# Start-up modulation blocks: matmul orientation, PSUM layout, and the PE/ACT/DVE handshake around the first norm

A Trainium2 kernel in raw Bass, reviewed for correctness before it was run.

## The reference

~~~python
import math
import jax
import jax.numpy as jnp
from jax import lax
import numpy as np
D_MODEL = 1024
BATCH = 1
SEQ = 512
DEPTH = 2
GRID_W = 64
CTX_LEN = 256
N_EVEN = (DEPTH + 1) // 2
N_ODD = DEPTH // 2
FOURIER_GROUPS = 4
FOURIER_DIM = 128
FOURIER_WIDTH = FOURIER_GROUPS * FOURIER_DIM
NA_HEADS = 8
NA_HEAD_DIM = 64
NA_WIDTH = NA_HEADS * NA_HEAD_DIM
NA_KH_MAX = 8
NA_KW = 16
AB_IN = FOURIER_WIDTH + 3 * NA_WIDTH
AB_OUT = FOURIER_WIDTH + NA_WIDTH
DIFF_HEADS = 8
DIFF_HEAD_DIM = 64
DIFF_V_DIM = 2 * DIFF_HEAD_DIM
DIFF_QK_WIDTH = DIFF_HEADS * 2 * DIFF_HEAD_DIM
DIFF_V_WIDTH = DIFF_HEADS * DIFF_V_DIM
ROPE_THETA = 10000.0
Q_BLOCK = 128
MLP_HIDDEN = 4 * D_MODEL
NORM_EPS = 1e-6
SUBLN_EPS = 1e-5
NEG_INF = -1e30
kernel_name = 'hybrid_fourier_natten_diffattn_dit'
def rms_norm(x, g, eps=NORM_EPS):
    xf = x.astype(jnp.float32)
    y = xf * lax.rsqrt(jnp.mean(xf * xf, axis=-1, keepdims=True) + eps)
    return (y * g.astype(jnp.float32)).astype(x.dtype)
def modulate(x, g, shift, scale):
    return rms_norm(x, g) * (1.0 + scale) + shift
def squared_relu_mlp(h, w_in, w_out):
    return jnp.square(jax.nn.relu(h @ w_in)) @ w_out
def to_heads(t, n_heads):
    b, l, _ = t.shape
    return t.reshape(b, l, n_heads, -1).transpose(0, 2, 1, 3)
def dense_attention(q, k, v):
    s = jnp.einsum('bhqd,bhkd->bhqk', q, k).astype(jnp.float32) * (q.shape[-1] ** -0.5)
    p = jax.nn.softmax(s, axis=-1).astype(v.dtype)
    return jnp.einsum('bhqk,bhkd->bhqd', p, v)
def fourier_mix(f):
    b, l, _ = f.shape
    z = f.reshape(b, l, FOURIER_GROUPS, FOURIER_DIM).astype(jnp.float32)
    y = jnp.fft.fft2(z, axes=(1, 3), norm='ortho').real
    return y.reshape(b, l, FOURIER_WIDTH).astype(f.dtype)
def neighbourhood_attention(q, k, v, kc, vc, rpb):
    b, n, _ = q.shape
    h, d, w = NA_HEADS, NA_HEAD_DIM, GRID_W
    rows_n = n // w
    kh = min(NA_KH_MAX, rows_n)
    def grid(t):
        return t.reshape(b, rows_n, w, h, d).transpose(0, 3, 1, 2, 4)
    qg = grid(q) * (d ** -0.5)
    kg, vg = grid(k), grid(v)
    kch, vch = to_heads(kc, h), to_heads(vc, h)
    r = jnp.arange(rows_n)
    col = jnp.arange(w)
    row_start = jnp.clip(r - kh // 2, 0, rows_n - kh)
    key_rows = row_start[:, None] + jnp.arange(kh)
    k_win = kg[:, :, key_rows]
    v_win = vg[:, :, key_rows]
    col_start = jnp.clip(col - NA_KW // 2, 0, w - NA_KW)
    in_win = (col[None, :] >= col_start[:, None]) & (col[None, :] < col_start[:, None] + NA_KW)
    dr = key_rows - r[:, None] + (NA_KH_MAX - 1)
    dc = jnp.clip(col[None, :] - col[:, None], -(NA_KW - 1), NA_KW - 1) + (NA_KW - 1)
    bias = rpb[:, dr[:, None, :, None], dc[None, :, None, :]].astype(jnp.float32)
    s_win = jnp.einsum('bhrqd,bhrjkd->bhrqjk', qg, k_win).astype(jnp.float32) + bias
    s_win = jnp.where(in_win[:, None, :], s_win, NEG_INF)
    s_ctx = jnp.einsum('bhrqd,bhkd->bhrqk', qg, kch).astype(jnp.float32)
    s = jnp.concatenate([s_win.reshape(b, h, rows_n, w, kh * w), s_ctx], axis=-1)
    p = jax.nn.softmax(s, axis=-1).astype(v.dtype)
    p_win = p[..., :kh * w].reshape(b, h, rows_n, w, kh, w)
    p_ctx = p[..., kh * w:]
    o = (jnp.einsum('bhrqjk,bhrjkd->bhrqd', p_win, v_win)
         + jnp.einsum('bhrqk,bhkd->bhrqd', p_ctx, vch))
    return o.transpose(0, 2, 3, 1, 4).reshape(b, n, NA_WIDTH)
def fourier_na_mixer(hl, hc, w_in, w_out, rpb, with_ctx_out):
    splits = [FOURIER_WIDTH, FOURIER_WIDTH + NA_WIDTH, FOURIER_WIDTH + 2 * NA_WIDTH]
    fl, ql, kl, vl = jnp.split(hl @ w_in, splits, axis=-1)
    fc, qc, kc, vc = jnp.split(hc @ w_in, splits, axis=-1)
    yl = jnp.concatenate([fourier_mix(fl), neighbourhood_attention(ql, kl, vl, kc, vc, rpb)], axis=-1) @ w_out
    if not with_ctx_out:
        return yl, None
    oc = dense_attention(to_heads(qc, NA_HEADS), to_heads(kc, NA_HEADS), to_heads(vc, NA_HEADS))
    oc = oc.transpose(0, 2, 1, 3).reshape(hc.shape[0], hc.shape[1], NA_WIDTH)
    yc = jnp.concatenate([fourier_mix(fc), oc], axis=-1) @ w_out
    return yl, yc
def axial_rope(t, rows, cols):
    half = t.shape[-1] // 2
    nf = half // 2
    inv_freq = ROPE_THETA ** (-jnp.arange(nf, dtype=jnp.float32) / nf)
    def rotate(u, pos):
        ang = pos.astype(jnp.float32)[:, None] * inv_freq
        cos = jnp.cos(ang)[:, None, None, :]
        sin = jnp.sin(ang)[:, None, None, :]
        u = u.astype(jnp.float32)
        u1, u2 = u[..., :nf], u[..., nf:]
        return jnp.concatenate([u1 * cos - u2 * sin, u1 * sin + u2 * cos], axis=-1)
    out = jnp.concatenate([rotate(t[..., :half], rows), rotate(t[..., half:], cols)], axis=-1)
    return out.astype(t.dtype)
def diff_attn_core(q, k, v, lam):
    s = jnp.einsum('bhiqd,bhikd->bhiqk', q, k).astype(jnp.float32) * (q.shape[-1] ** -0.5)
    p = jax.nn.softmax(s, axis=-1)
    a = (p[:, :, 0] - lam * p[:, :, 1]).astype(v.dtype)
    return jnp.einsum('bhqk,bhkd->bhqd', a, v)
def diff_attention_mixer(hl, hc, w_qkv, w_out, lq1, lk1, lq2, lk2, subln_g, lam_init, rows, cols, with_ctx_out):
    h, d, dv = DIFF_HEADS, DIFF_HEAD_DIM, DIFF_V_DIM
    def project(x_):
        b_, l_, _ = x_.shape
        q, k, v = jnp.split(x_ @ w_qkv, [DIFF_QK_WIDTH, 2 * DIFF_QK_WIDTH], axis=-1)
        return q.reshape(b_, l_, h, 2, d), k.reshape(b_, l_, h, 2, d), v.reshape(b_, l_, h, dv)
    ql, kl, vl = project(hl)
    qc, kc, vc = project(hc)
    ql, kl = axial_rope(ql, rows, cols), axial_rope(kl, rows, cols)
    lam = (jnp.exp(jnp.sum((lq1 * lk1).astype(jnp.float32)))
           - jnp.exp(jnp.sum((lq2 * lk2).astype(jnp.float32))) + lam_init)
    kc_h = kc.transpose(0, 2, 3, 1, 4)
    vc_h = vc.transpose(0, 2, 1, 3)
    k_all = jnp.concatenate([kc_h, kl.transpose(0, 2, 3, 1, 4)], axis=3)
    v_all = jnp.concatenate([vc_h, vl.transpose(0, 2, 1, 3)], axis=2)
    b, n = hl.shape[0], hl.shape[1]
    nb = n // Q_BLOCK
    q_blocks = ql.reshape(b, nb, Q_BLOCK, h, 2, d).transpose(1, 0, 3, 4, 2, 5)
    ol = lax.map(lambda qb: diff_attn_core(qb, k_all, v_all, lam), q_blocks)
    ol = ol.transpose(1, 0, 3, 2, 4).reshape(b, n, h, dv)
    def head_out(o):
        o = rms_norm(o, subln_g, SUBLN_EPS) * (1.0 - lam_init)
        return o.reshape(o.shape[0], o.shape[1], DIFF_V_WIDTH) @ w_out
    yl = head_out(ol)
    if not with_ctx_out:
        return yl, None
    oc = diff_attn_core(qc.transpose(0, 2, 3, 1, 4), kc_h, vc_h, lam).transpose(0, 2, 1, 3)
    return yl, head_out(oc)
def setup_inputs(seed: int = 0) -> dict:
    key = jax.random.key(seed)
    ks = jax.random.split(key, 22)
    D = D_MODEL
    def nrm(k, shape, scale):
        return jax.random.normal(k, shape, jnp.float32) * scale
    return {
        'x': nrm(ks[0], (BATCH, SEQ, D), 1.0),
        'c': nrm(ks[1], (BATCH, D), 1.0),
        'ctx': nrm(ks[2], (BATCH, CTX_LEN, D), 1.0),
        'c_ctx': nrm(ks[3], (D,), 1.0),
        'w_mod': nrm(ks[4], (DEPTH, D, 6 * D), 0.5 * D ** -0.5),
        'b_mod': nrm(ks[5], (DEPTH, 6 * D), 0.02),
        'norm_mix_g': 1.0 + nrm(ks[6], (DEPTH, D), 0.02),
        'norm_mlp_g': 1.0 + nrm(ks[7], (DEPTH, D), 0.02),
        'w_mlp_in': nrm(ks[8], (DEPTH, D, MLP_HIDDEN), D ** -0.5),
        'w_mlp_out': nrm(ks[9], (DEPTH, MLP_HIDDEN, D), MLP_HIDDEN ** -0.5),
        'w_in_ab': nrm(ks[10], (N_EVEN, D, AB_IN), D ** -0.5),
        'w_out_ab': nrm(ks[11], (N_EVEN, AB_OUT, D), AB_OUT ** -0.5),
        'na_rpb': nrm(ks[12], (N_EVEN, NA_HEADS, 2 * NA_KH_MAX - 1, 2 * NA_KW - 1), 0.1),
        'w_qkv_diff': nrm(ks[13], (N_ODD, D, 2 * DIFF_QK_WIDTH + DIFF_V_WIDTH), D ** -0.5),
        'w_out_diff': nrm(ks[14], (N_ODD, DIFF_V_WIDTH, D), DIFF_V_WIDTH ** -0.5),
        'diff_lq1': nrm(ks[15], (N_ODD, DIFF_HEAD_DIM), 0.1),
        'diff_lk1': nrm(ks[16], (N_ODD, DIFF_HEAD_DIM), 0.1),
        'diff_lq2': nrm(ks[17], (N_ODD, DIFF_HEAD_DIM), 0.1),
        'diff_lk2': nrm(ks[18], (N_ODD, DIFF_HEAD_DIM), 0.1),
        'diff_subln_g': 1.0 + nrm(ks[19], (N_ODD, DIFF_V_DIM), 0.02),
        'final_norm_g': 1.0 + nrm(ks[20], (D,), 0.02),
    }
def reference(x, c, ctx, c_ctx, w_mod, b_mod, norm_mix_g, norm_mlp_g, w_mlp_in, w_mlp_out,
              w_in_ab, w_out_ab, na_rpb, w_qkv_diff, w_out_diff, diff_lq1, diff_lk1, diff_lq2, diff_lk2,
              diff_subln_g, final_norm_g):
    n = x.shape[1]
    t = jnp.arange(n)
    rows, cols = t // GRID_W, t % GRID_W
    c_act = jax.nn.silu(c)
    cc_act = jax.nn.silu(c_ctx)
    xl, xc = x, ctx
    for i in range(DEPTH):
        last = i == DEPTH - 1
        ml = jnp.split((c_act @ w_mod[i] + b_mod[i])[:, None, :], 6, axis=-1)
        mc = jnp.split(cc_act @ w_mod[i] + b_mod[i], 6, axis=-1)
        hl = modulate(xl, norm_mix_g[i], ml[0], ml[1])
        hc = modulate(xc, norm_mix_g[i], mc[0], mc[1])
        j = i // 2
        if i % 2 == 0:
            yl, yc = fourier_na_mixer(hl, hc, w_in_ab[j], w_out_ab[j], na_rpb[j], not last)
        else:
            lam_init = 0.8 - 0.6 * math.exp(-0.3 * i)
            yl, yc = diff_attention_mixer(hl, hc, w_qkv_diff[j], w_out_diff[j], diff_lq1[j], diff_lk1[j],
                                          diff_lq2[j], diff_lk2[j], diff_subln_g[j], lam_init,
                                          rows, cols, not last)
        xl = xl + ml[2] * yl
        xl = xl + ml[5] * squared_relu_mlp(modulate(xl, norm_mlp_g[i], ml[3], ml[4]), w_mlp_in[i], w_mlp_out[i])
        if not last:
            xc = xc + mc[2] * yc
            xc = xc + mc[5] * squared_relu_mlp(modulate(xc, norm_mlp_g[i], mc[3], mc[4]), w_mlp_in[i], w_mlp_out[i])
    return rms_norm(xl, final_norm_g)
_drawn_inputs = setup_inputs
def setup_inputs(seed=0):
    import zlib
    import numpy as np
    out = dict(_drawn_inputs(seed))
    spreads = {}
    factors = {'norm_mix_g': 8.0,
     'norm_mlp_g': 4.524,
     'na_rpb': 8.0,
     'diff_lq1': 6.785,
     'diff_lk1': 8.0,
     'diff_lq2': 7.208,
     'diff_lk2': 200.0,
     'diff_subln_g': 200.0,
     'final_norm_g': 25.963}
    for name, (base, spread) in spreads.items():
        noise = np.random.default_rng([zlib.crc32(name.encode()), seed]).standard_normal(out[name].shape)
        drawn = base * np.exp(spread * noise) if base else spread * noise
        out[name] = jnp.asarray(drawn.astype(out[name].dtype))
    for name, factor in factors.items():
        out[name] = (out[name] * factor).astype(out[name].dtype)
    return out
~~~

## The kernel before

This version passed the check below.

Parts that the change does not touch are left out, as marked.

~~~python
from contextlib import ExitStack, contextmanager
import numpy as np
import concourse.bass as bass
from concourse import mybir
F32 = mybir.dt.float32
F32R = mybir.dt.float32r
ALU = mybir.AluOpType
ACT = mybir.ActivationFunctionType
AX = mybir.AxisListType
P = 128
D = 1024
KT = D // P
LAT, CTX = 512, 256
TOK = LAT + CTX
NT = TOK // P
ROWS, COLS = 8, 64
HEADS, HD = 8, 64
HID_BLOCKS = 4
EPS, SUB_EPS = 1e-6, 1e-5
LAM_INIT = 0.8 - 0.6 * float(np.exp(-0.3))
NEG = -1e30
STAGES = [("f", 4), ("q0", 4), ("k0", 4), ("dft", 5), ("v0", 4), ("out0", 8), ("mlp0", 64),
          ("k1", 8), ("q1", 8), ("v1", 8), ("out1", 8), ("mlp1", 64)]
FIRST, UNITS = {}, 0
# ... lines 25 to 27 left out
SLOTS = 4
AHEAD = 3
WINDOW = [0, 64, 192, 256]
VARIANT = [0, 1, 1, 2]
START = [0, 2, 1, 3]
RING = 4
# ... lines 34 to 42 left out
MOD_AT = [range(0, 3), range(3, 6), range(6, 8), ()]
PROBS = 3
class Steps:
    def __init__(self, eng, sem):
        self.eng, self.sem, self.n = eng, sem, 0
    def wait(self, ins):
        ins.then_inc(self.sem, 1)
        self.n = self.n + 1
# ... lines 51 to 58 left out
def build(nc, t):
    ctx = ExitStack()
    with ctx:
# ... lines 62 to 172 left out
        k1_at = rest + size(HEADS, LAT)
        sq_at = [rest + size(i + 1, LAT) for i in range(HEADS - 1)] + [k1_at + size(TOK)]
        osq = [at(f"osq{i}", [P, LAT], F32, sq_at[i]) for i in range(HEADS)]
        oneh = at("oneh", [P, HEADS, HEADS], F32, k1_at + size(TOK) + size(LAT))
        selh = at("selh", [HEADS, HEADS, P], F32, k1_at + size(6, TOK))
        v1_at = rest + size(HEADS, LAT + TOK)
        sub_r = at("sub_r", [P, 2, LAT], F32, v1_at)
        sub_x = at("sub_x", [P, 2, LAT], F32, v1_at + size(2, LAT))
        ps = ctx.enter_context(nc.psum_tensor("ps", [P, 8, 512], F32))
        def sem(name):
            return ctx.enter_context(nc.semaphore(name))
        consts_in = sem("consts_in")
        x_in = sem("x_in")
        xr_in = sem("xr_in")
        table_in = sem("table_in")
        shift_in = sem("shift_in")
        oneh_in = sem("oneh_in")
        hi_made = sem("hi_made")
        lo_made = sem("lo_made")
        unit_done = sem("unit_done")
        mod_used = sem("mod_used")
        mod_summed = sem("mod_summed")
        mod_rows = sem("mod_rows")
        mod_done = sem("mod_done")
        exp_c = sem("exp_c")
        cact_ok = sem("cact_ok")
        half_summed = sem("half_summed")
        half_out = sem("half_out")
        half_turned = sem("half_turned")
        ones_ok = sem("ones_ok")
        lam_mm = sem("lam_mm")
        lam_exp = sem("lam_exp")
        lam_ok = sem("lam_ok")
        relu_made = sem("relu_made")
        relu_used = sem("relu_used")
        hid_made = sem("hid_made")
        x_added = sem("x_added")
        first_done = sem("first_done")
        first_added = sem("first_added")
        first_t = sem("first_t")
        sq_made = sem("sq_made")
        sq_summed = sem("sq_summed")
        norm_sum = sem("norm_sum")
        norm_sqrt = sem("norm_sqrt")
        norm_diag = sem("norm_diag")
        norm_rows = sem("norm_rows")
        t_made = sem("t_made")
        aff_made = sem("aff_made")
        hh_made = sem("hh_made")
        h_made = sem("h_made")
        out_made = sem("out_made")
        out_stored = sem("out_stored")
        dsteps = sem("dsteps")
        f_hi_s = sem("f_hi_s")
        f_out = sem("f_out")
        qk_out = sem("qk_out")
# ... lines 229 to 305 left out
        V_BANK = [0, 1, 2, 3, 6, 7]
        NORM_TOK = [TOK, TOK, TOK, LAT, LAT]
        PAIRS = LAT // 256
        def parts(n):
            return [(xl, 0, slice(0, LAT))] + ([(xc, 1, slice(LAT, TOK))] if n == TOK else [])
        ADDED = {1: 0, 2: 32, 3: 40, 4: 72}
# ... lines 312 to 320 left out
        def _(sp):
# ... lines 322 to 335 left out
            for n, m in enumerate(START):
                if n == 3:
                    sp.wait_ge(half_summed, 1)
                for j in range(2):
                    sl = slice(4 * j, 4 * j + 4)
                    sp.dma_start(big[:, n % 3, sl], t["w_mod"][m][:, sl]).then_inc(big_in[n % 3][j], 16)
                if n == 1:
                    sp.dma_start(xl[:], t["x"]).then_inc(x_in, 16)
# ... lines 344 to 407 left out
        def _(pool):
# ... lines 409 to 412 left out
            def lows(first, last):
                for u in range(first + AHEAD, last + AHEAD):
                    low(u, u % SLOTS)
            def norm(i):
                pool.wait_ge(h_made, KT * i + 1)
                for k in range(1, KT):
# ... lines 419 to 517 left out
        def _(act):
            def high(u, s, n):
# ... lines 520 to 522 left out
                else:
                    act.wait_ge(unit_done, u - (SLOTS - 1))
                nc.scalar.activation(w_hi[:, s], raw[:, s], ACT.Copy).then_inc(hi_made, 1)
            def high_u(u):
                high(u, u % SLOTS, 16 * (u // SLOTS + 1))
# ... lines 528 to 532 left out
                if m >= 2:
                    act.wait_ge(sq_summed, 6 * i + m - 1)
                elif i:
                    act.wait_ge(sqp_summed[1], 2 * i)
                for x, _, cols in parts(NORM_TOK[i]):
                    ins = nc.scalar.activation(tmp_b[:, m % 2, cols], x[:, m], ACT.Square)
                ins.then_inc(sq_made, 1)
            def squares_part(i, m, j):
                x, _, cols, tok = part(i, j)
                if i and j == 0:
                    act.wait_ge(first_added, 2 * (i - 1) + m - 5)
                elif i:
                    act.wait_ge(x_added, ADDED[i] + m + 1)
                act.wait_ge(sq_summed, 6 * i + m - 1)
                nc.scalar.activation(tmp_b[:, m % 2, tok], x[:, m, cols], ACT.Square).then_inc(sqp_made[j], 1)
            def norm_root(i, j):
                c = slice(part(i, j)[3].start // P, part(i, j)[3].stop // P)
                act.wait_ge(norm_sum, 2 * i + j + 1)
                nc.scalar.activation(stat[:, 40 + c.start:40 + c.stop], ps[:, 6 + j, 0:width(c)],
                                     ACT.Sqrt, bias=eps_c[:, 0:1], scale=1.0 / D).then_inc(norm_sqrt, 1)
            def tail(i):
                squares_part(i, 6, 0)
                squares_part(i, 7, 0)
                squares_part(i, 6, 1)
                norm_root(i, 0)
                squares_part(i, 7, 1)
                norm_root(i, 1)
            def norm(i, before_4=None):
                n = NORM_TOK[i]
                for k in range(KT):
                    if k == 0:
                        for j in range(2):
                            _, v, _, tok = part(i, j)
                            act.wait_ge(first_t if j == 0 else t_made, i + 1 if j == 0 else KT * i + 1)
                            ins = nc.scalar.activation(tmp_b[:, 0, tok], tmp_a[:, 0, tok], ACT.Identity,
                                                       scale=gs[:, i, v, 0:1], bias=gate(i // 2, 3 * (i % 2), v, 0))
                        ins.then_inc(aff_made, 1)
                        continue
                    if k == 4 and before_4:
                        before_4()
                    act.wait_ge(t_made, KT * i + k + 1)
                    if k >= 2:
                        act.wait_ge(h_made, KT * i + k - 1)
                    for _, v, cols in parts(n):
                        ins = nc.scalar.activation(tmp_b[:, k % 2, cols], tmp_a[:, k % 2, cols], ACT.Identity,
                                                   scale=gs[:, i, v, k:k + 1],
                                                   bias=gate(i // 2, 3 * (i % 2), v, k))
                    ins.then_inc(aff_made, 1)
            def mlp(layer):
                u0 = FIRST[f"mlp{layer}"]
                def blk(b, last):
                    for i in range(16):
                        u = u0 + i
                        if not (last and (i == 15 or layer == 1 and i + AHEAD >= 16)):
                            high_b(u + AHEAD, b)
                        if i < 8:
                            act.wait_ge(unit_done, u + 16 * b + 1)
                            a = ha(layer, b, i)
                            if i >= 2:
                                act.wait_ge(relu_used, a - 1)
                            for bank, c0, n in both[:2 - layer]:
                                ins = nc.scalar.activation(tmp_a[:, i % 2, c0:c0 + n],
                                                           ps[:, 2 * (u % 2) + bank, 0:n], ACT.Relu)
                            ins.then_inc(relu_made, 1)
                        elif last and i < 14:
                            squares(2 + 2 * layer, i - 8)
                    if last:
                        tail(2 + 2 * layer)
                with act.Fori(0, HID_BLOCKS - 1) as b:
                    blk(b, False)
                blk(HID_BLOCKS - 1, True)
            act.wait_ge(consts_in, 16 * 7)
            nc.scalar.activation(ctmp[:], cond[:], ACT.Exp, scale=-1.0).then_inc(exp_c, 1)
            act.wait_ge(lam_mm, 1)
            nc.scalar.activation(lam_t[:, 2:4], ps[:, 6, 0:2], ACT.Exp).then_inc(lam_exp, 1)
            def half_rows(m):
                act.wait_ge(half_summed, m + 1)
                if m >= 2:
                    act.wait_ge(half_turned, m - 1)
                nc.scalar.activation(mod_acc[0:2, m % 2], ps[0:2, m % 2], ACT.Copy).then_inc(half_out, 1)
            half_rows(0)
            half_rows(1)
            act.wait_ge(x_in, 32)
            for m in range(6):
                squares(0, m)
            for m in (6, 7):
                for j in range(2):
                    squares_part(0, m, j)
            norm_root(0, 0)
            norm_root(0, 1)
            high_u(0)
            high_u(1)
            norm(0, lambda: (half_rows(2), half_rows(3)))
            high_u(2)
            for i in range(4):
                u = FIRST["f"] + i
                high_u(u + AHEAD)
                act.wait_ge(unit_done, u + 1)
                for bank, c0, n in both:
                    ins = nc.scalar.activation(f_hi[:, i, c0:c0 + n], ps[:, 2 * (u % 2) + bank, 0:n], ACT.Copy)
                ins.then_inc(f_hi_s, 1)
            act.wait_ge(table_in, 16)
            nc.scalar.activation(dft_hi[:], dft_raw[:], ACT.Copy).then_inc(dft_hi_s, 1)
            for name, dst, scale in (("q0", q0, -1.0 / 8), ("k0", k0, 1.0)):
                for i in range(4):
                    u = FIRST[name] + i
                    high_u(u + AHEAD)
                    act.wait_ge(unit_done, u + 1)
                    for bank, c0, n in both:
                        ins = nc.scalar.activation(dst[:, i, c0:c0 + n], ps[:, 2 * (u % 2) + bank, 0:n],
                                                   ACT.Copy, scale=scale)
                    ins.then_inc(qk_out, 1)
            act.wait_ge(dft_lo_s, 1)
            for n in range(2 * NT):
                act.wait_ge(u_mm, n + 1)
                nc.scalar.activation(u_hi[:, n // 2, 2 * (n % 2):2 * (n % 2) + 2].rearrange("p g c -> p (g c)"),
                                     ps[:, V_BANK[n % 6]], ACT.Copy).then_inc(u_hi_s, 1)
            for i in range(5):
                high_u(FIRST["dft"] + i + AHEAD)
            for g in range(4):
                act.wait_ge(unit_done, FIRST["dft"] + 4)
                nc.scalar.activation(y_hi[:, g, 0:LAT], ps[:, g], ACT.Copy).then_inc(y_hi_s, 1)
            for g in range(2):
                act.wait_ge(unit_done, FIRST["dft"] + 5)
                nc.scalar.activation(y_hi[:, 2 * g:2 * g + 2, LAT:TOK],
                                     ps[:, 6 + g].rearrange("p (g c) -> p g c", g=2), ACT.Copy).then_inc(y_hi_s, 1)
            for i in range(4):
                high_u(FIRST["v0"] + i + AHEAD)
            def swaps(h):
# ... lines 662 to 664 left out
                nc.scalar.activation(q2b[o:o + 64, h % 2], q2a[e:e + 64, h % 2].bitcast(F32),
                                     ACT.Copy).then_inc(js, 1)
            def p_high(n):
                c = 4 if n % NT < 4 else 2
# ... lines 669 to 671 left out
                nc.scalar.activation(pt0[:, n % 2, 0:c, 0:P], ps[:, 3 + n % 2, 0:128 * c].rearrange("p (c q) -> p c q", c=c),
                                     ACT.Copy).then_inc(th_made, 1)
            def bias_high(h, v):
                if h:
                    act.wait_ge(s_made, 6 * h - 2)
                act.wait_ge(bias_ok, h + 1)
                nc.scalar.activation(bias_hi[v][:], bias[:, h % 2, v], ACT.Copy).then_inc(bh_made, 1)
            def out_half(r):
                h, j, e = r // 3, r % 3, 64 * (r // 3 % 2)
# ... lines 681 to 683 left out
                nc.scalar.activation(osum[e:e + 64, h % 2, 256 * j:256 * j + 256].rearrange("p (t q) -> p t q", q=P),
                                     pv_ps[64:128, 2 * j:2 * j + 2, 0:P], ACT.Copy).then_inc(oc_made, 1)
            def out_high(r):
                h, j, e = r // 3, r % 3, 64 * (r // 3 % 2)
                act.wait_ge(od_made, r + 1)
                sl = slice(256 * j, 256 * j + 256)
                nc.scalar.activation(o0_hi[e:e + 64, h // 2, sl], osum[e:e + 64, h % 2, sl], ACT.Copy).then_inc(oh_made, 1)
            act.wait_ge(mod_done, 10)
            nc.scalar.activation(ident_r[:], ident[:], ACT.Copy).then_inc(ident_ok, 1)
            for v in range(3):
                bias_high(0, v)
            act.wait_ge(unit_done, FIRST["out0"])
            for n in range(NT):
                nc.scalar.activation(v0[:, n, :, 0:HD], ps[:, V_BANK[n]].rearrange("p (h d) -> p h d", d=HD),
                                     ACT.Copy).then_inc(v0_hi_s, 1)
                if n == 1:
                    swaps(0)
# ... lines 701 to 733 left out
            for i in range(16):
                u = FIRST["k1"] + i
                high_u(u + AHEAD)
                if i < 8:
                    act.wait_ge(unit_done, u + 1)
                    nc.scalar.activation(k1[:, i, LAT:TOK], ps[:, 2 * (u % 2) + 1, 0:CTX], ACT.Copy).then_inc(kc_out, 1)
            def keys_high1(h, i):
                e = 64 * i
                if h >= 2 and i == 0:
                    act.wait_ge(s1, 8 * (h - 1))
                nc.scalar.activation(ak2[h % 2][i][e:e + 64], k1[e:e + 64, h], ACT.Copy).then_inc(kh1, 1)
            def swaps1(h, i):
                e, o, a, b = 64 * i, 64 - 64 * i, aq2a[h % 2][i], aq2b[h % 2][i]
                act.wait_ge(jl1, 2 * h + i + 1)
                nc.scalar.activation(a[o:o + 64], b[e:e + 64].bitcast(F32), ACT.Copy)
                nc.scalar.activation(b[o:o + 64], a[e:e + 64].bitcast(F32), ACT.Copy).then_inc(js1, 1)
            for j in range(2):
                for i in range(4):
# ... lines 752 to 760 left out
                for n in range(NT):
                    nc.scalar.activation(v1[:, n, 512 * j:512 * j + 512], ps[:, V_BANK[n]], ACT.Copy).then_inc(v1_out, 1)
            def p_high1(n):
                act.wait_ge(tr1, n + 1)
# ... lines 765 to 770 left out
            def out_copy(m):
                act.wait_ge(pv1, m + 1)
                nc.scalar.activation(o_raw[:, m // 2, 256 * (m % 2):256 * (m % 2) + 256], ps[:, 6 + m % 2, 0:256],
                                     ACT.Copy).then_inc(o1, 1)
            def exps(n, i):
                act.wait_ge(m1, 2 * n + i + 1)
# ... lines 777 to 823 left out
        def _(dve):
            st = Steps(dve, dsteps)
            V = nc.vector
# ... lines 827 to 846 left out
            def extract(m):
# ... lines 848 to 850 left out
                for v in range(2):
                    ins = tt(acc[:, v], ps[:, 4 + v].rearrange("p (c q) -> p c q", c=4), idb, op=ALU.mult)
                    ins.then_inc(dsteps, 1)
                    st.n = st.n + 1
                dve.wait_ge(dsteps, st.n)
                st.wait(V.tensor_reduce(modr[:], acc, AX.X, ALU.add))
                one = bass.ds(m, 1)
                for v in range(2):
                    ins = tt(mods[:, one, v, :], modr[:, v:v + 1, :], b_mod[:, one, :], op=ALU.add)
                ins.then_inc(mod_done, 1)
            def scales(i):
                m = 12 * (i // 2) + 2 * (1 + 3 * (i % 2))
                dve.wait_ge(mod_done, m + 2)
                for v in range(2):
                    ins = V.scalar_tensor_tensor(out=gs[:, i, v].rearrange("p (a b) -> p a b", a=2),
                                                 in0=mods[:, m:m + 2, v, :], scalar=1.0,
                                                 in1=gains[:, i].rearrange("p (a b) -> p a b", a=2),
                                                 op0=ALU.add, op1=ALU.mult)
                st.wait(ins)
            def sum_squares(i, m):
                n = NORM_TOK[i]
# ... lines 872 to 874 left out
                else:
                    dve.wait_ge(sq_summed, 6 * i + m)
                    tt(ssum[:, 0:n], ssum[:, 0:n], tmp_b[:, m % 2, 0:n], op=ALU.add).then_inc(sq_summed, 1)
            def sum_part(i, m, j):
                tok = part(i, j)[3]
                dve.wait_ge(sqp_made[j], 2 * i + m - 5)
                dve.wait_ge(sq_summed, 6 * i + 6)
                if m == 7:
                    dve.wait_ge(sqp_summed[j], 2 * i + 1)
                tt(ssum[:, tok], ssum[:, tok], tmp_b[:, m % 2, tok], op=ALU.add).then_inc(sqp_summed[j], 1)
            def norm_root(i, j):
                c0, c1 = part(i, j)[3].start // P, part(i, j)[3].stop // P
                dve.wait_ge(norm_sqrt, 2 * i + j + 1)
                st.wait(V.reciprocal(stat[:, 48 + c0:48 + c1], stat[:, 40 + c0:40 + c1]))
                for c in range(c0, c1):
                    ins = V.tensor_scalar(diag[:, c], ident[:], stat[:, 48 + c:49 + c], None, ALU.mult)
                ins.then_inc(norm_diag, 1)
            def add_part(i, m, j):
# ... lines 893 to 900 left out
                V.scalar_tensor_tensor(out=x[:, m, cols], in0=ps[:, 2 * (u % 2) + j, 0:width(cols)],
                                       scalar=gate((i - 1) // 2, 2 if i % 2 else 5, v, m), in1=x[:, m, cols],
                                       op0=ALU.mult, op1=ALU.add).then_inc(x_added if j else first_added, 1)
            def tail(i):
                add_part(i, 6, 0)
# ... lines 906 to 914 left out
                norm_root(i, 1)
            def norm(i, before_4=None):
                n = NORM_TOK[i]
                for k in range(KT + 1):
# ... lines 919 to 946 left out
            def hidden(layer, b, i):
# ... lines 948 to 954 left out
                dve.wait_ge(relu_used, a + 1)
                st.wait(V.tensor_copy(hid_hi[:, i, 0:n], tmp_b[:, i % 2, 0:n]))
                tt(hid_lo[:, i, 0:n], tmp_b[:, i % 2, 0:n], hid_hi[:, i, 0:n].bitcast(F32),
                   op=ALU.subtract).then_inc(hid_made, 1)
            def mlp(layer):
# ... lines 960 to 981 left out
                                extract(12 + i // 4 + 4 * b)
                    if last:
                        tail(2 + 2 * layer)
                if layer == 0:
                    per = 8 + 4 * (16 + 3)
                else:
                    per = 8
                with st.loop(HID_BLOCKS - 1, per) as b:
                    blk(b, False)
                blk(HID_BLOCKS - 1, True)
            st.wait(V.memset(ones[:], 1.0))
            V.memset(eps_c[:, 0:1], EPS)
            st.wait(V.memset(eps_c[:, 1:2], SUB_EPS))
            dve.sem_inc(ones_ok, 1)
            dve.wait_ge(consts_in, 16 * 7)
            lam = lam_in[:].rearrange("p (a b) -> p a b", b=2)
            tt(lam_t[0:HD, 0:2], lam[:, :, 0], lam[:, :, 1], op=ALU.mult).then_inc(lam_ok, 1)
            dve.wait_ge(exp_c, 1)
            st.wait(V.tensor_scalar(ctmp[:], ctmp[:], 1.0, None, ALU.add))
            st.wait(V.reciprocal(ctmp[:], ctmp[:]))
            tt(cact[:], cond[:], ctmp[:], op=ALU.mult).then_inc(cact_ok, 1)
            dve.wait_ge(cact_ok, 1)
            V.tensor_scalar(subg[:, 1:2], subg[:, 0:1], 1.0 - LAM_INIT, None, ALU.mult)
            dve.wait_ge(lam_exp, 1)
            st.wait(V.scalar_tensor_tensor(out=lam_t[:, 4:5], in0=lam_t[:, 3:4], scalar=LAM_INIT,
                                           in1=lam_t[:, 2:3], op0=ALU.subtract, op1=ALU.subtract))
            def half_add(n):
                dve.wait_ge(half_turned, n + 1)
                tt(mods[:, START[n]], ps[:, 2 + n % 2, 0:8].rearrange("p (c v) -> p v c", v=2),
                   b_mod[:, START[n]].unsqueeze(1).broadcast_to([P, 2, 4]), op=ALU.add).then_inc(mod_done, 1)
            def half_scale(a):
                dve.wait_ge(mod_done, 2 * a + 2)
                for v in range(2):
                    ins = V.scalar_tensor_tensor(out=gs[:, 0, v, 4 * a:4 * a + 4], in0=mods[:, 2 + a, v, :], scalar=1.0,
                                                 in1=gains[:, 0, 4 * a:4 * a + 4], op0=ALU.add, op1=ALU.mult)
                st.wait(ins)
            half_add(0)
            half_add(1)
            half_scale(0)
            for k in range(6):
                sum_squares(0, k)
            for m in (6, 7):
                for j in range(2):
                    sum_part(0, m, j)
            norm_root(0, 0)
            norm_root(0, 1)
            norm(0, lambda: (half_add(2), half_add(3), half_scale(1)))
            mod_steps(mix_mods(-1))
            for i in range(12):
                u = FIRST["f"] + i
                if i < 4:
                    dve.wait_ge(f_hi_s, i + 1)
                    for bank, c0, n in both:
                        ins = tt(f_lo[:, i, c0:c0 + n], ps[:, 2 * (u % 2) + bank, 0:n],
                                 f_hi[:, i, c0:c0 + n].bitcast(F32), op=ALU.subtract)
                    ins.then_inc(f_out, 1)
                if i == 4:
                    dve.wait_ge(dft_hi_s, 1)
                    tt(dft_lo[:], dft_raw[:], dft_hi[:].bitcast(F32), op=ALU.subtract).then_inc(dft_lo_s, 1)
                    dve.wait_ge(dft_lo_s, 1)
                if i == 2:
# ... lines 1043 to 1053 left out
            for g in range(4):
                dve.wait_ge(y_hi_s, g + 1)
                tt(y_lo[:, g, 0:LAT], ps[:, g], y_hi[:, g, 0:LAT].bitcast(F32), op=ALU.subtract).then_inc(y_lo_s, 1)
            for g in range(2):
                dve.wait_ge(y_hi_s, 5 + g)
# ... lines 1059 to 1067 left out
            def keys_low(h):
                e, o, p = 64 * (h % 2), 64 - 64 * (h % 2), h % 2
                dve.wait_ge(kh0, h + 1)
                tt(k2[o:o + 64, p], k0[e:e + 64, h // 2], k2[e:e + 64, p].bitcast(F32), op=ALU.subtract).then_inc(jk, 1)
            def least(n):
                dve.wait_ge(s_made, n + 1)
                w = 512 if n % 6 < 4 else 256
                V.tensor_reduce(stat[:, n % 4:n % 4 + 1], ps[:, n % 3, 0:w], AX.X, ALU.min).then_inc(m_made, 1)
            def normalise(n):
                w = 512 if n % 6 < 4 else 256
                dve.wait_ge(e_made, n + 1)
                st.wait(V.reciprocal(stat[:, 8 + n % 4:9 + n % 4], stat[:, 4 + n % 4:5 + n % 4]))
                V.tensor_scalar(prob0[:, n % PROBS, 0:w], prob0[:, n % PROBS, 0:w], stat[:, 8 + n % 4:9 + n % 4],
                                None, ALU.mult).then_inc(p_made, 1)
            def p_low(n):
                c = 4 if n % 6 < 4 else 2
# ... lines 1084 to 1086 left out
            def out_sum(r):
                h, j, e = r // 3, r % 3, 64 * (r // 3 % 2)
                dve.wait_ge(oc_made, r + 1)
                o = osum[e:e + 64, h % 2, 256 * j:256 * j + 256].rearrange("p (t q) -> p t q", q=P)
                st.wait(tt(o, pv_ps[0:64, 2 * j:2 * j + 2, 0:P], o, op=ALU.add))
                tt(o, pv_ps[0:64, 2 * j:2 * j + 2, P:2 * P], o, op=ALU.add).then_inc(od_made, 1)
            dve.wait_ge(unit_done, FIRST["out0"])
            heads_high(0)
# ... lines 1095 to 1135 left out
            for i in range(16):
# ... lines 1137 to 1140 left out
                dve.wait_ge(unit_done, u + 1)
                st.wait(V.stream_shuffle(rt[:, 0], src, swap))
                V.scalar_tensor_tensor(out=rt[:, 1], in0=src, scalar=f, in1=cosb[:], op0=ALU.mult,
                                       op1=ALU.mult).then_inc(rope_read, 1)
                st.wait(V.scalar_tensor_tensor(out=rt[:, 2], in0=rt[:, 0], scalar=f, in1=sinb[:], op0=ALU.mult, op1=ALU.mult))
                dve.wait_ge(rope_read, i + 1)
                st.wait(tt(dst, rt[:, 1], rt[:, 2], op=ALU.add))
            dve.sem_inc(rope_done, 1)
            def keys_low1(h, i):
# ... lines 1150 to 1158 left out
            def coef(n):
                dve.wait_ge(e1, 2 * n + 2)
                c, d = 22 + 2 * (n % 3), 28 + 2 * (n % 3)
                st.wait(V.reciprocal(stat[:, d:d + 2], stat[:, c:c + 2]))
                V.tensor_scalar(stat[:, d + 1:d + 2], stat[:, d + 1:d + 2], lam_t[:, 4:5], None, ALU.mult).then_inc(c1, 1)
            def combine(n):
                d = 28 + 2 * (n % 3)
                dve.wait_ge(g1, n + 1)
                V.scalar_tensor_tensor(out=aprob[:, n % 3, 0], in0=aprob[:, n % 3, 0], scalar=stat[:, d:d + 1],
                                       in1=aprob[:, n % 3, 1], op0=ALU.mult, op1=ALU.add).then_inc(a1, 1)
            def p_low1(n):
                dve.wait_ge(th1, n + 1)
# ... lines 1171 to 1191 left out
            for h in range(HEADS + 1):
                if h < HEADS:
                    dve.wait_ge(sub_bc, h + 1)
                    if h >= 2:
                        dve.wait_ge(sub_lo, h - 1)
                    tt(sub_x[:, h % 2], o_raw[:, h], ps[:, 4 + h % 2], op=ALU.mult).then_inc(sub_t, 1)
                if h >= 1:
                    dve.wait_ge(sub_hi, h)
# ... lines 1200 to 1218 left out
        def _(pe):
            mm = nc.tensor.matmul
            def three(out, a, b, start, stop, last=None):
                mm(out, a[0], b[1], start=start, stop=False)
                mm(out, a[1], b[0], start=False, stop=False)
                return mm(out, a[0], b[0], start=False, stop=stop)
            def unit(u, s, par, hi, lo, chunks, k_wait=None):
                pe.wait_ge(lo_made, u + 1)
                for k in range(KT):
# ... lines 1228 to 1249 left out
            def h_wait(i):
                return lambda k: pe.wait_ge(h_made, KT * i + k + 1)
            h_t = (lambda k: h_hi[:, k], lambda k: h_lo[:, k])
            hid_t = (lambda k: hid_hi[:, k], lambda k: hid_lo[:, k])
# ... lines 1254 to 1265 left out
            def norm_spread(i, j):
                tok = part(i, j)[3]
                pe.wait_ge(norm_diag, 2 * i + j + 1)
                mm(ps[:, 6 + j, 0:width(tok)], ones[:], diag[:].rearrange("p c q -> p (c q)")[:, tok],
                   start=True, stop=True).then_inc(norm_rows, 1)
            def tail(i, u, hi, lo):
                def half(m, j):
# ... lines 1273 to 1288 left out
                norm_spread(i, 1)
            def values(u, j, start, stop, banks_free=None):
                s = u % SLOTS
                pe.wait_ge(lo_made, u + 1)
# ... lines 1293 to 1301 left out
            def mlp(layer):
                u0 = FIRST[f"mlp{layer}"]
                chunks = both[:2 - layer]
                def blk(b, last):
                    for i in range(16):
# ... lines 1307 to 1309 left out
                        if i == 0:
                            pe.wait_ge(x_added, xa(layer, b, 0) - 1)
                            unit_pair(u + 16 * b, u % SLOTS, u % 2, *h_t, chunks,
                                      lambda: pe.wait_ge(x_added, xa(layer, b, 0)), h_wait(1 + 2 * layer))
                        elif i == 1:
                            continue
                        elif i < 8:
                            pe.wait_ge(relu_made, ha(layer, b, i) - 1)
                        elif i < 10:
                            pe.wait_ge(relu_made, ha(layer, b, i) - 1)
                        else:
                            pe.wait_ge(x_added, xa(layer, b, i - 8) - 1)
                        if 2 <= i < 8:
                            unit(u + 16 * b, u % SLOTS, u % 2, *h_t, chunks)
                        elif i >= 8:
                            unit(u + 16 * b, u % SLOTS, u % 2, *hid_t, chunks,
                                 (lambda k: pe.wait_ge(hid_made, ha(layer, b, k) + 1)) if i == 8 else None)
                        if layer == 0 and not last and i % 4 == 3:
                            pe.wait_ge(mod_done, 12 + 4 * b + i // 4)
                            mod_mm(12 + 4 * b + i // 4)
                with pe.Fori(0, HID_BLOCKS - 1) as b:
                    blk(b, False)
                blk(HID_BLOCKS - 1, True)
                tail(2 + 2 * layer, u0 + 16 * HID_BLOCKS - 2, *hid_t)
            pe.wait_ge(ones_ok, 1)
            pe.wait_ge(lam_ok, 1)
            mm(ps[:, 6, 0:2], ones[0:HD, :], lam_t[0:HD, 0:2], start=True, stop=True).then_inc(lam_mm, 1)
            def half_mm(m):
                if m == 0:
                    pe.wait_ge(cact_ok, 1)
                if m >= 2:
                    pe.wait_ge(half_out, m - 1)
                for k in range(KT):
                    if k % 4 == 0:
                        pe.wait_ge(big_in[m % 3][k // 4], 16 * (m // 3 + 1))
                    ins = mm(ps[0:2, m % 2], cact[:, k], big[:, m % 3, k], start=k == 0, stop=k == KT - 1)
                ins.then_inc(half_summed, 1)
            def half_turn(m):
                pe.wait_ge(half_out, m + 1)
                if m >= 2:
                    pe.wait_ge(mod_done, m - 1)
                for c in range(4):
                    ins = mm(ps[:, 2 + m % 2, 2 * c:2 * c + 2], mod_acc[0:2, m % 2, P * c:P * c + P], ident[0:2, 0:2],
                             start=True, stop=True)
                ins.then_inc(half_turned, 1)
            half_mm(0)
            half_mm(1)
            half_turn(0)
            half_turn(1)
            norm_sums(0, 0)
            norm_sums(0, 1)
            norm_spread(0, 0)
            norm_spread(0, 1)
            half_mm(2)
            half_mm(3)
            half_turn(2)
            half_turn(3)
            pe.wait_ge(mod_done, 4)
            for i in range(12):
                u = FIRST["f"] + i
                if 2 <= i < 6:
                    pe.wait_ge(f_out, i - 1)
                elif i >= 6:
                    pe.wait_ge(qk_out, i - 5)
                if i == 0:
                    unit_pair(u, u % SLOTS, u % 2, *h_t, both, lambda: None, h_wait(0))
                elif i >= 2:
                    unit(u, u % SLOTS, u % 2, *h_t, both)
                if i == 2:
                    mod_mm(4)
                elif i >= 4 and i % 2 == 0:
                    pe.wait_ge(mod_done, 3 + i // 2)
                    mod_mm(3 + i // 2)
            pe.wait_ge(f_out, 4)
            pe.wait_ge(dft_lo_s, 1)
            pe.wait_ge(qk_out, 8)
            for n in range(2 * NT):
                tok = slice(P * (n // 2), P * (n // 2) + P)
                if n >= 6:
                    pe.wait_ge(u_lo_s, n - 5)
                for j in range(2):
                    g = 2 * (n % 2) + j
                    ins = three(ps[:, V_BANK[n % 6], 256 * j:256 * j + 256], (f_hi[:, g, tok], f_lo[:, g, tok]),
                                (dft_hi[:], dft_lo[:]), True, True)
                ins.then_inc(u_mm, 1)
            pe.wait_ge(mod_done, 9)
            mod_mm(9)
            pe.wait_ge(u_lo_s, 2 * NT)
# ... lines 1398 to 1469 left out
            N0 = 6 * HEADS
            pe.wait_ge(mod_done, 10)
            pe.wait_ge(ident_ok, 1)
            scores(0)
# ... lines 1474 to 1484 left out
            for i in range(6):
# ... lines 1486 to 1488 left out
                unit(u, u % SLOTS, u % 2, mix_hi, mix_lo, both,
                     (lambda k: pe.wait_ge(ol_made, HEADS) if k == 4 else None) if i == 0 else None)
                if i in (2, 5):
                    pe.wait_ge(mod_done, 9 + (i + 1) // 3)
                    mod_mm(9 + (i + 1) // 3)
            tail(1, FIRST["mlp0"] - 2, mix_hi, mix_lo)
            mlp(0)
            unit_pair(FIRST["k1"], FIRST["k1"] % SLOTS, FIRST["k1"] % 2, *h_t, both, lambda: None, h_wait(2))
            for i in range(2, 16):
                u = FIRST["k1"] + i
# ... lines 1499 to 1503 left out
            for j in range(2):
                for i in range(4):
                    values(FIRST["v1"] + 4 * j + i, i, i == 0, i == 3,
                           (lambda n: pe.wait_ge(v1_out, n + 1)) if j == 1 and i == 0 else None)
            def scores1(n):
                h, t_ = n // 4, n % 4
# ... lines 1510 to 1582 left out
_OUT = (P, KT, LAT)
# ... lines 1584 to 1665 left out
def kernel(**inputs):
# ... lines 1667 to 1670 left out
    t = {k: nc.dram_tensor(k + "_dram", v.shape, mybir.dt.from_np(v.dtype), kind="ExternalInput").ap()
         for k, v in data.items()}
    t["out"] = nc.dram_tensor("out_dram", _OUT, F32, kind="ExternalOutput").ap()
# ... lines 1674 to 1680 left out
~~~

## The change

The first four modulation blocks were computed as two-row products, copied out by ACT, and turned into columns by small matmuls against the identity. This version makes the weight block the stationary operand and the two conditioning columns the moving one, so the result lands directly with the feature on the partition. The two contraction halves go to separate columns of one bank, and DVE adds them with the bias. The ACT copies, the turning matmuls and two semaphores go away, and the third block moves ahead of the first norm's sums.

~~~diff
--- before.py
+++ after.py
@@ -196,10 +196,8 @@
         mod_done = sem("mod_done")
         exp_c = sem("exp_c")
         cact_ok = sem("cact_ok")
         half_summed = sem("half_summed")
-        half_out = sem("half_out")
-        half_turned = sem("half_turned")
         ones_ok = sem("ones_ok")
         lam_mm = sem("lam_mm")
         lam_exp = sem("lam_exp")
         lam_ok = sem("lam_ok")
@@ -556,9 +554,9 @@
                 squares_part(i, 6, 1)
                 norm_root(i, 0)
                 squares_part(i, 7, 1)
                 norm_root(i, 1)
-            def norm(i, before_4=None):
+            def norm(i):
                 n = NORM_TOK[i]
                 for k in range(KT):
                     if k == 0:
                         for j in range(2):
@@ -567,10 +565,8 @@
                             ins = nc.scalar.activation(tmp_b[:, 0, tok], tmp_a[:, 0, tok], ACT.Identity,
                                                        scale=gs[:, i, v, 0:1], bias=gate(i // 2, 3 * (i % 2), v, 0))
                         ins.then_inc(aff_made, 1)
                         continue
-                    if k == 4 and before_4:
-                        before_4()
                     act.wait_ge(t_made, KT * i + k + 1)
                     if k >= 2:
                         act.wait_ge(h_made, KT * i + k - 1)
                     for _, v, cols in parts(n):
@@ -604,15 +600,8 @@
             act.wait_ge(consts_in, 16 * 7)
             nc.scalar.activation(ctmp[:], cond[:], ACT.Exp, scale=-1.0).then_inc(exp_c, 1)
             act.wait_ge(lam_mm, 1)
             nc.scalar.activation(lam_t[:, 2:4], ps[:, 6, 0:2], ACT.Exp).then_inc(lam_exp, 1)
-            def half_rows(m):
-                act.wait_ge(half_summed, m + 1)
-                if m >= 2:
-                    act.wait_ge(half_turned, m - 1)
-                nc.scalar.activation(mod_acc[0:2, m % 2], ps[0:2, m % 2], ACT.Copy).then_inc(half_out, 1)
-            half_rows(0)
-            half_rows(1)
             act.wait_ge(x_in, 32)
             for m in range(6):
                 squares(0, m)
             for m in (6, 7):
@@ -621,9 +610,9 @@
             norm_root(0, 0)
             norm_root(0, 1)
             high_u(0)
             high_u(1)
-            norm(0, lambda: (half_rows(2), half_rows(3)))
+            norm(0)
             high_u(2)
             for i in range(4):
                 u = FIRST["f"] + i
                 high_u(u + AHEAD)
@@ -1005,11 +994,12 @@
             dve.wait_ge(lam_exp, 1)
             st.wait(V.scalar_tensor_tensor(out=lam_t[:, 4:5], in0=lam_t[:, 3:4], scalar=LAM_INIT,
                                            in1=lam_t[:, 2:3], op0=ALU.subtract, op1=ALU.subtract))
             def half_add(n):
-                dve.wait_ge(half_turned, n + 1)
-                tt(mods[:, START[n]], ps[:, 2 + n % 2, 0:8].rearrange("p (c v) -> p v c", v=2),
-                   b_mod[:, START[n]].unsqueeze(1).broadcast_to([P, 2, 4]), op=ALU.add).then_inc(mod_done, 1)
+                dve.wait_ge(half_summed, n + 1)
+                s = ps[:, n % 2, 0:16].rearrange("p (j c v) -> p j v c", j=2, v=2)
+                st.wait(tt(modr[:], s[:, 0], b_mod[:, START[n]].unsqueeze(1).broadcast_to([P, 2, 4]), op=ALU.add))
+                tt(mods[:, START[n]], s[:, 1], modr[:], op=ALU.add).then_inc(mod_done, 1)
             def half_scale(a):
                 dve.wait_ge(mod_done, 2 * a + 2)
                 for v in range(2):
                     ins = V.scalar_tensor_tensor(out=gs[:, 0, v, 4 * a:4 * a + 4], in0=mods[:, 2 + a, v, :], scalar=1.0,
@@ -1333,38 +1323,28 @@
                 tail(2 + 2 * layer, u0 + 16 * HID_BLOCKS - 2, *hid_t)
             pe.wait_ge(ones_ok, 1)
             pe.wait_ge(lam_ok, 1)
             mm(ps[:, 6, 0:2], ones[0:HD, :], lam_t[0:HD, 0:2], start=True, stop=True).then_inc(lam_mm, 1)
-            def half_mm(m):
-                if m == 0:
+            def half_mm(n):
+                if n == 0:
                     pe.wait_ge(cact_ok, 1)
-                if m >= 2:
-                    pe.wait_ge(half_out, m - 1)
-                for k in range(KT):
-                    if k % 4 == 0:
-                        pe.wait_ge(big_in[m % 3][k // 4], 16 * (m // 3 + 1))
-                    ins = mm(ps[0:2, m % 2], cact[:, k], big[:, m % 3, k], start=k == 0, stop=k == KT - 1)
+                if n >= 2:
+                    pe.wait_ge(mod_done, n - 1)
+                for j in range(2):
+                    pe.wait_ge(big_in[n % 3][j], 16 * (n // 3 + 1))
+                    for c in range(4):
+                        for k in range(4 * j, 4 * j + 4):
+                            ins = mm(ps[:, n % 2, 8 * j + 2 * c:8 * j + 2 * c + 2], big[:, n % 3, k, P * c:P * c + P],
+                                     cact[:, k], start=k % 4 == 0, stop=k % 4 == 3)
                 ins.then_inc(half_summed, 1)
-            def half_turn(m):
-                pe.wait_ge(half_out, m + 1)
-                if m >= 2:
-                    pe.wait_ge(mod_done, m - 1)
-                for c in range(4):
-                    ins = mm(ps[:, 2 + m % 2, 2 * c:2 * c + 2], mod_acc[0:2, m % 2, P * c:P * c + P], ident[0:2, 0:2],
-                             start=True, stop=True)
-                ins.then_inc(half_turned, 1)
             half_mm(0)
             half_mm(1)
-            half_turn(0)
-            half_turn(1)
+            half_mm(2)
             norm_sums(0, 0)
             norm_sums(0, 1)
             norm_spread(0, 0)
             norm_spread(0, 1)
-            half_mm(2)
             half_mm(3)
-            half_turn(2)
-            half_turn(3)
             pe.wait_ge(mod_done, 4)
             for i in range(12):
                 u = FIRST["f"] + i
                 if 2 <= i < 6:
~~~

## The check

The check is the build for the chip, then a run in the instruction-level simulator with its race detector on. The run must end, and the outputs must be finite and agree with the reference within bounds. The ways it can end:

A. it passes
B. a data race: two accesses to the same memory (SBUF, PSUM or DRAM) that nothing orders, a PSUM bank conflict among them
C. a semaphore race: a wait that different increments can meet, or an increment or clear that is not ordered with a wait and can change what the wait sees
D. deadlock or hang: instructions wait on each other for ever, whether the build finds the cycle, the simulator stops, or the run times out
E. NaN or inf turns up in an output or on the way
F. wrong values: finite, but they differ from the reference by more than the check allows
G. a read of memory that was never written or still holds another tile's data, or an access out of bounds
H. the build refuses the kernel: no space, an operand or instruction that the hardware rules do not allow, or a check of the builder such as low-precision accumulation
I. the chip stops the program with an error

## The review, before the run

**Values and layout.** `half_mm` writes column `8*j + 2*c + v` as the sum over k in 4j..4j+3 of `big[:, n % 3, k, P*c:P*c+P]`.T @ `cact[:, k]`. DVE reads the same 16 columns with `"p (j c v) -> p j v c", j=2, v=2`, so c = 4 and `s[:, 0]` is [P, 2, 4]. `modr` has that shape (`extract` uses `modr[:, v:v + 1, :]`), and so does the broadcast bias. Half 0 plus bias plus half 1 is the full 1024-term sum in fp32. All 16 columns × 128 partitions are written, so nothing unwritten is read.

**Accumulation flags.** Each (j, c) group runs its four matmuls back to back, with `start=k % 4 == 0` and `stop=k % 4 == 3`. The Trainium skill's PSUM page says a starting matmul clears written-bits over the whole bank but leaves the data. No earlier group is still open, so nothing is lost. The removed `half_turn` also put four started groups in one bank.

**Banks 0 and 1.**
- `half_mm(2)` reuses bank 0 after `pe.wait_ge(mod_done, 1)`, and `half_mm(3)` reuses bank 1 after 2.
- `mod_done` is raised by the second add, and the first add is already waited through `st.wait`. Both DVE reads are therefore over before the rewrite.
- The units touch banks 0–3 only after `pe.wait_ge(mod_done, 4)`.
- Concurrent pairs, such as `half_add(0)` against `half_mm(1)`, use different banks.

**Bank 6.** ACT reads `ps[:, 6, 0:2]` for `lam_exp`, and the first norm's sums go to banks 6 and 7. The old `half_out` waits happened to order these. Now `half_mm(2)` waits for `mod_done` ≥ 1, and DVE passed `dve.wait_ge(lam_exp, 1)` before `half_add(0)`. The order still holds.

**`big` slots.** SP waits `half_summed` ≥ 1 before block 3 enters slot 0. That increment sits on the last of the 32 matmuls of `half_mm(0)`. PE waits `big_in[n % 3][j]` for 16, then 32 at n = 3, and j matches the slice `4*j:4*j+4` that SP loads.

**Counts and progress.** `half_summed` reaches 4 and `mod_done` reaches 4, as before.
- `half_mm(2)` needs only block 2's load and `half_add(0)`, neither of which needs the norm.
- `half_mm(3)` follows `norm_spread(0, 1)`, whose `norm_diag` precedes DVE's `norm(0, ...)`.
- DVE's fourth-step callback waits for `half_summed` 3 and 4, both reachable.
- The extra `st.wait` calls lie outside the loops, so `per` is unaffected.

**ACT after the removal.** The scale and shift for k ≥ 4 were never ordered by `half_rows`. ACT waits `t_made`, which DVE should raise for k = 4 after its callback. That part of the DVE norm is not shown, but it is unchanged.

**Operand rules.** Each DVE add has one PSUM input and one SBUF input. The Vector engine cannot take two from PSUM, and this code does not. A moving width of 2 in the same dtypes was already used by `half_turn`.

**Least trusted place: `modr`.** It is a single buffer. `half_add(1)` writes it right after `half_add(0)` reads it, and between them stands only a wait on `half_summed`, which says nothing about that read. The pair `half_add(2)` / `half_add(3)` is the same, since `half_mm(3)` waits only for `mod_done` ≥ 2. `half_add(1)` to `half_add(2)` is covered by `half_scale(0)`.

Both accesses are DVE instructions, read first and write second, in a strict FIFO queue. The Trainium skill's VectorE page documents the same-engine danger for read-after-write, and that case is covered here by `st.wait`. A later write cannot overtake the earlier op's reads on an in-order datapath, so values are safe. The remaining risk is a race detector that demands a semaphore for same-engine write-after-read too. The visible code has no clear precedent either way.

A: 0.76, B: 0.14, C: 0.01, D: 0.02, E: 0.01, F: 0.02, G: 0.01, H: 0.02, I: 0.01

Forecast: A

## The result

The version failed with a data race.

~~~text
RaceCondition: Single-core race (core 0)
WRITE(modr_66) without proper synchronization with prior op READ(modr_66) which is DVE instruction #11, but this WRITE is only synchronized with DVE instructions through #10.
Prior Instruction I-3730 : DVE TensorTensor wait:S[dsteps]>=6 out=[dt.float32@mods_58_set:[[192, 128], [1, 8]]] in=[dt.float32@ps_set+8:[[4096, 128], [1, 2], [2, 4]], dt.float32@modr_66_set:[[8, 128], [1, 8]]] op=AluOpType.add  update:S[mod_done]++1
Current Instruction I-3732 : DVE TensorTensor wait:S[half_summed]>=2 out=[dt.float32@modr_66_set:[[8, 128], [1, 8]]] in=[dt.float32@ps_set+512:[[4096, 128], [1, 2], [2, 4]], dt.float32@b_mod_sb_59_set+8:[[96, 128], [0, 2], [1, 4]]] op=AluOpType.add  update:S[dsteps]++1
~~~

## The repair

A later version passed the same check. Against the failing version:

~~~diff
--- before.py
+++ after.py
@@ -990,18 +990,20 @@
             st.wait(V.reciprocal(ctmp[:], ctmp[:]))
             tt(cact[:], cond[:], ctmp[:], op=ALU.mult).then_inc(cact_ok, 1)
             dve.wait_ge(cact_ok, 1)
             V.tensor_scalar(subg[:, 1:2], subg[:, 0:1], 1.0 - LAM_INIT, None, ALU.mult)
             dve.wait_ge(lam_exp, 1)
             st.wait(V.scalar_tensor_tensor(out=lam_t[:, 4:5], in0=lam_t[:, 3:4], scalar=LAM_INIT,
                                            in1=lam_t[:, 2:3], op0=ALU.subtract, op1=ALU.subtract))
             def half_add(n):
                 dve.wait_ge(half_summed, n + 1)
+                if n:
+                    dve.wait_ge(mod_done, n)
                 s = ps[:, n % 2, 0:16].rearrange("p (j c v) -> p j v c", j=2, v=2)
                 st.wait(tt(modr[:], s[:, 0], b_mod[:, START[n]].unsqueeze(1).broadcast_to([P, 2, 4]), op=ALU.add))
                 tt(mods[:, START[n]], s[:, 1], modr[:], op=ALU.add).then_inc(mod_done, 1)
             def half_scale(a):
                 dve.wait_ge(mod_done, 2 * a + 2)
                 for v in range(2):
                     ins = V.scalar_tensor_tensor(out=gs[:, 0, v, 4 * a:4 * a + 4], in0=mods[:, 2 + a, v, :], scalar=1.0,
                                                  in1=gains[:, 0, 4 * a:4 * a + 4], op0=ALU.add, op1=ALU.mult)
                 st.wait(ins)
~~~

## Why

The fault is the scratch buffer `modr` in the new `half_add`. Each call writes it and then reads it:

`st.wait(tt(modr[:], s[:, 0], ...))`
`tt(mods[:, START[n]], s[:, 1], modr[:], op=ALU.add).then_inc(mod_done, 1)`

The write is followed by a wait, so the read of the same call is ordered. The read only raises `mod_done`, and nothing in the next call waits on that. The next call opens with `dve.wait_ge(half_summed, n + 1)`, which is raised by PE.

The message identifies the two trips:
- The prior instruction reads `ps_set+8`, which is bank 0, half j = 1, and writes `mods` at offset 0, which is `START[0]`. It is the second add of `half_add(0)`.
- The current instruction reads `ps_set+512`, which is bank 1, and `b_mod` at +8, which is `START[1]` = 2 blocks of 4. It is the first add of `half_add(1)`.

The numbers agree with the code:
- DVE's instructions up to that point are three memsets, the `lam_t` product, the two `ctmp` steps, `cact`, `subg` and the `lam_t[:, 4:5]` step, which makes nine.
- The first add of `half_add(0)` is #10 and the second is #11.
- The `st.wait` calls on that path are two memsets, two `ctmp` steps, the `lam_t` step and #10, which makes six. That is the `wait:S[dsteps]>=6` on the prior instruction.
- So DVE has waited for its own work through #10, and #11 is covered by no wait.

`half_summed` ≥ 2 cannot cover it. `half_mm(1)` waits for `big_in` only, because its `mod_done` wait applies for `n >= 2`. PE can finish it before #11 has read `modr`. The detector does not take queue order on DVE as an ordering, so it reports a write after an unfinished read.

The version before had no such pair. Its `half_add` wrote `mods` in one add, with no scratch buffer.

The repair adds two lines:

`if n:`
`dve.wait_ge(mod_done, n)`

In the lines shown, only DVE raises `mod_done`: once per `half_add`, and later in `extract`. `mod_done` ≥ n therefore means that the reading add of call n − 1 has completed. The wait cannot block for ever, since that increment stands earlier in the same engine's code.

- At n = 1 it removes the reported race.
- At n = 3 it is needed as well. `half_add(2)` and `half_add(3)` stand next to each other in the callback, and `half_mm(3)` waits only for `mod_done` ≥ 2. The tool stopped before that pair, so this rests on the code.
- At n = 2 it is redundant, because `half_scale(0)` has already waited for `mod_done` ≥ 2.

This is a real ordering of read before write, not a way round the detector. The printed repair has no other lines, and that version passed the same check.

Two copies of `modr` would separate neighbouring calls too; that was not run. The failing run does not show whether the values would have been right without the wait.

## On a chip

Probably only the checker objects. Both adds run in order on DVE, and the Trainium skill's VectorE page measures stale data on one engine for a read after a write, while nothing shown reports harm from a later write overtaking an earlier read. No chip run was made, so this is an inference from that page and the code.

## The review in hindsight

The review found the exact pair: "`half_add(1)` writes it right after `half_add(0)` reads it, and between them stands only a wait on `half_summed`". It also named the second pair and rightly cleared the one between `half_add(1)` and `half_add(2)`. It then forecast A, with 0.14 on B.

The weak step was to rest the forecast on "A later write cannot overtake the earlier op's reads on an in-order datapath, so values are safe." That argues about values, while the check also runs a race detector. The review named a detector that demands a semaphore here as the remaining risk, but gave it too little weight.

"The visible code has no clear precedent either way" was too quick. The rope loop ends each trip with `st.wait(tt(dst, rt[:, 1], rt[:, 2], op=ALU.add))`, and the next trip rewrites `rt`, so that reuse is waited for. In the `f` loop, PE waits `mod_done` before `mod_mm` from `i` = 4 on; if `extract` opens with a wait on the result of `mod_mm` (those lines are left out), its reuse of `modr` there is kept behind the earlier reads as well. Neither proves the detector's rule, but both point the same way. No visible line closed the suspicion, so the forecast should have been B.

## What to carry to other kernels

When a change splits one instruction into two with a scratch buffer between them, check the next trip's write against this trip's read, not only the read against its own write. Under this race detector, program order on DVE does not order a write after a read; a semaphore wait that implies the read has completed, or an explicit drain, is needed. A wait on a producer engine serves only if the producer's increment is itself ordered, directly or through other waits, after the completed read. An argument that the values come out right does not settle a check that includes a race detector.
